# A change to a kernel

A Trainium2 kernel in Tile. Each change is traced through the code before it is run; then its result is given, and at the end why.

## The inputs

From the reference program:

~~~python
D_MODEL = 2048
BATCH = 1
SEQ = 256
DEPTH = 1
GLA_HEADS = 4
GLA_DK = D_MODEL // (2 * GLA_HEADS)
GLA_DV = D_MODEL // GLA_HEADS
GLA_RANK = 16
GLA_TAU = 16.0
GLA_CHUNK = 64
FOX_HEADS = 8
FOX_DH = 128
FOX_BLOCK = 128
D_FF = 5632
CONV_W = 3
PLE_DIM = 256
LN_EPS = 1e-5
RMS_EPS = 1e-6
ALPHA = (2 * DEPTH) ** 0.25
BETA = (8 * DEPTH) ** -0.25
GLA_QK = GLA_HEADS * GLA_DK
GLA_V = GLA_HEADS * GLA_DV
FOX_W = FOX_HEADS * FOX_DH
SPLITS = (GLA_QK, GLA_QK, GLA_V, GLA_V, GLA_RANK,
          FOX_W, FOX_W, FOX_W, FOX_HEADS,
          D_MODEL, D_MODEL)
N_IN = sum(SPLITS)
kernel_name = "hybrid_gla_fox_gated_merge_deepnorm"
_drawn_inputs = setup_inputs
def setup_inputs(seed: int = 0) -> dict:
    key = jax.random.key(seed)
    ks = jax.random.split(key, 24)
    f32 = jnp.float32
    def nrm(k, shape, scale):
        return jax.random.normal(k, shape, f32) * scale
    L = DEPTH
    return {
        "x": nrm(ks[0], (BATCH, SEQ, D_MODEL), 1.0),
        "p": nrm(ks[1], (DEPTH, BATCH, SEQ, PLE_DIM), 1.0),
        "w_in": nrm(ks[2], (L, D_MODEL, N_IN), D_MODEL ** -0.5),
        "w_gla_lr": nrm(ks[3], (L, GLA_RANK, GLA_QK), GLA_RANK ** -0.5),
        "b_gla_lr": nrm(ks[4], (L, GLA_QK), 0.1),
        "gla_norm_g": 1.0 + nrm(ks[5], (L, GLA_DV), 0.02),
        "b_forget": jax.random.uniform(ks[6], (L, FOX_HEADS), f32, 1.0, 5.0),
        "w_branch_gla": nrm(ks[7], (L, GLA_V, D_MODEL), GLA_V ** -0.5),
        "w_branch_fox": nrm(ks[8], (L, FOX_W, D_MODEL), FOX_W ** -0.5),
        "w_out": nrm(ks[9], (L, D_MODEL, D_MODEL), BETA * D_MODEL ** -0.5),
        "ln1_g": 1.0 + nrm(ks[10], (L, D_MODEL), 0.02),
        "ln1_b": nrm(ks[11], (L, D_MODEL), 0.02),
        "w_gate": nrm(ks[12], (L, D_MODEL, D_FF), D_MODEL ** -0.5),
        "w_up": nrm(ks[13], (L, D_MODEL, D_FF), D_MODEL ** -0.5),
        "conv_w": nrm(ks[14], (L, CONV_W, D_FF), CONV_W ** -0.5),
        "conv_b": nrm(ks[15], (L, D_FF), 0.02),
        "w_down": nrm(ks[16], (L, D_FF, D_MODEL), BETA * D_FF ** -0.5),
        "ln2_g": 1.0 + nrm(ks[17], (L, D_MODEL), 0.02),
        "ln2_b": nrm(ks[18], (L, D_MODEL), 0.02),
        "w_ple_gate": nrm(ks[19], (L, D_MODEL, D_MODEL), D_MODEL ** -0.5),
        "w_ple_proj": nrm(ks[20], (L, PLE_DIM, D_MODEL), BETA * PLE_DIM ** -0.5),
    }
def setup_inputs(seed=0):
    import zlib
    import numpy as np
    out = dict(_drawn_inputs(seed))
    spreads = {}
    factors = {'w_gla_lr': 3.426,
     'b_gla_lr': 8.0,
     'gla_norm_g': 8.0,
     'ln1_g': 2.847,
     'ln1_b': 2.868,
     'conv_b': 8.0,
     'ln2_g': 2.95,
     'ln2_b': 2.962}
    for name, (base, spread) in spreads.items():
        noise = np.random.default_rng([zlib.crc32(name.encode()), seed]).standard_normal(out[name].shape)
        drawn = base * np.exp(spread * noise) if base else spread * noise
        out[name] = __import__('jax').numpy.asarray(drawn.astype(out[name].dtype))
    for name, factor in factors.items():
        out[name] = (out[name] * factor).astype(out[name].dtype)
    return out
~~~

## The kernel

This version passes the check below. Lines that stand in the diff are not repeated here, as marked.

~~~python
from contextlib import ExitStack
import numpy as np
import concourse.bass as bass
import concourse.tile as tile
from concourse import mybir
from concourse._compat import with_exitstack
F32 = mybir.dt.float32
F32R = mybir.dt.float32r
U8 = mybir.dt.uint8
AF = mybir.ActivationFunctionType
ALU = mybir.AluOpType
AX = mybir.AxisListType
PSUM = bass.MemoryType.PSUM
DRAM = bass.MemoryType.DRAM
P = 128
D = 2048
S = 256
DFF = 5632
NF = DFF // P
H = 4
DK = 256
FH = 8
TAU = 16.0
ALPHA = 2 ** 0.25
# ... lines 25 to 37 stand in the diff
    ring = ctx.enter_context(tc.tile_pool(name="ring", bufs=4))
    big = ctx.enter_context(tc.tile_pool(name="big", bufs=15))
    sm = ctx.enter_context(tc.tile_pool(name="sm", bufs=2))
    early = ctx.enter_context(ExitStack())
    ec = early.enter_context(tc.tile_pool(name="ec", bufs=1))
    pmm = ctx.enter_context(tc.tile_pool(name="pmm", bufs=6, space=PSUM))
    pmx = ctx.enter_context(tc.tile_pool(name="pmx", bufs=2, space=PSUM))
    dr = ctx.enter_context(tc.tile_pool(name="dr", bufs=1, space=DRAM))
    def s8(shape, dt=F32, name=None):
        return big.tile(shape, dt, tag="S8", name=name)
    def t1(name):
        return sm.tile([P, 256], F32, tag="t1", bufs=6, name=name)
    def t2(name):
        return sm.tile([P, 512], F32, tag="t2", bufs=6, name=name)
    def mmtile(name):
        return pmm.tile([P, 512], F32, tag="mm", name=name)
    def mxtile(name):
        return pmx.tile([P, 512], F32, tag="mx", name=name)
    def copy(o, i, scale=1.0):
        nc.scalar.activation(o, i, AF.Copy, bias=0.0, scale=scale)
    ctx.enter_context(tc.manual_schedule(engines={mybir.EngineType.SP}))
    nc.scalar.preload_act_table_set("natural_log_exp_and_others")
    n_prep = [0]
    ready = {}
    def prep():
        u = n_prep[0]
        n_prep[0] += 1
        raw = ring.tile([P, 2048], F32, tag="raw", bufs=3, name=f"raw{u}")
        nc.sync.dma_start(raw, wu[u])
        his, los = [], []
        for h in range(2):
            src = raw[:, h * 1024:(h + 1) * 1024]
            hi = ring.tile([P, 1024], F32R, tag="hi", name=f"hi{u}_{h}")
            copy(hi, src)
            lo = ring.tile([P, 1024], F32R, tag="lo", name=f"lo{u}_{h}")
            nc.vector.tensor_tensor(lo, src, hi.bitcast(F32), ALU.subtract)
            his.append(hi)
            los.append(lo)
        ready[u] = (his, los)
    n_used = [0]
    NU = wu.shape[0]
    def unit():
        u = n_used[0]
        n_used[0] += 1
# ... lines 82 to 119 stand in the diff
            a = act[kt // 4]
            w0 = (hoff + i) * P
            nc.tensor.matmul(ps, lhsT=hi[i // 8 if hoff == 0 else 0][:, w0 % 1024:w0 % 1024 + P],
                             rhs=a[:, kt % 4, :], start=first and i == 0, stop=False)
            nc.tensor.matmul(ps[:, 256:512],
                             lhsT=lo[i // 8 if hoff == 0 else 0][:, w0 % 1024:w0 % 1024 + P],
                             rhs=a[:, kt % 4, 0:256], start=False, stop=last and i == n - 1)
    def comb(ps, o, scale=1.0, m=P):
        tmp = t1("tmp")
        copy(tmp[:m], ps[:m, 256:512], scale)
        if scale == 1.0:
            nc.vector.tensor_tensor(o, ps[:m, 0:256], tmp[:m], ALU.add)
# ... lines 132 to 152 stand in the diff
            while mixers:
                try:
                    next(mixers[0])
# ... lines 156 to 162 stand in the diff
        for i in range(main):
            hi, lo = unit()
            for j in range(2):
# ... lines 166 to 235 stand in the diff
                                 AF.Identity, scale=1.0,
                                 bias=chn[:, c_blr + 2 * h + c:c_blr + 2 * h + c + 1])
        g = t2("g")
        log_sigmoid(z, g, P, 512)
        nc.vector.tensor_tensor_scan(gb[:, h, :], reset, g, 0.0,
                                     ALU.mult, ALU.add)
    def gates_gen():
        for h in range(H):
            gla_gates(h)
            yield
# ... lines 246 to 252 stand in the diff
            ps = mmtile(f"ps{nm}{n}")
# ... lines 254 to 293 stand in the diff
            po = mxtile(f"po{h}")
            nc.tensor.matmul(po[:, 0:256], lhsT=fv[:, 0, h * P:h * P + P], rhs=pts[:, 0:256],
                             start=True, stop=False)
            nc.tensor.matmul(po[:, 128:256], lhsT=fv[:, 1, h * P:h * P + P],
                             rhs=pts[:, 256:384], start=False, stop=True)
            dst = ofT[h // 4][:, h % 4, :]
            copy(dst[:, 0:256], po[:, 0:256])
            nc.vector.tensor_tensor(dst[:, 256:512], po[:, 0:256],
                                    dst[:, 0:256].bitcast(F32), ALU.subtract)
            yield
    mixers.append(fox_gen())
    for nm, dst, sc in (("q", gq, 1.0 / 16.0), ("k", gk, 1.0)):
        for n in range(8):
            hi, lo = unit()
            ps = mmtile(f"ps{nm}{n}")
            w_unit(ps, hi, lo, xT, range(16), True, True)
            h, c = n // 2, n % 2
            comb(ps, dst[:, h, c * 256:c * 256 + 256], sc)
            pull(2)
    while mixers:
        pull(1)
    at = {}
    kq = s8([P, 4, 512], name="kq")
    nc.gpsimd.memset(kq, 0.0)
    kd, qd = [kq[:, i, :] for i in (0, 1)], [kq[:, i, :] for i in (2, 3)]
    at_all = s8([P, H, 384], name="at")
    nc.gpsimd.memset(at_all, 0.0)
    def a_gen():
        it = 0
        for h in range(H):
            q = gq[:, h, :]
            k = gk[:, h, :]
            b = gb[:, h, :]
            A = at[h] = at_all[:, h, :]
            for lev in range(9):
                if lev == 0:
                    kk, qq = k, q
                else:
                    L = 1 << lev
                    h2 = L // 2
                    kk, qq = kd[it % 2], qd[it % 2]
                    it += 1
                    v = lambda t: t.rearrange("p (n l) -> p n l", l=L)
                    e = t2("e")
                    mid = v(b)[:, :, h2 - 1:h2]
                    if lev < 8:
                        nc.vector.tensor_tensor(v(e), v(b), mid.broadcast_to([P, 512 // L, L]),
                                                ALU.subtract)
                        up = v(e)[:, :, h2:L]
                    else:
                        nc.vector.tensor_tensor(v(e)[:, :, 0:h2], v(b)[:, :, 0:h2],
                                                mid.broadcast_to([P, 2, h2]), ALU.subtract)
                        up = v(b)[:, :, h2:L]
                    nc.scalar.activation(v(e)[:, :, h2:L], up, AF.Exp, bias=0.0,
                                         scale=1.0 / TAU)
                    nc.scalar.activation(v(e)[:, :, 0:h2], v(e)[:, :, 0:h2], AF.Exp, bias=0.0,
                                         scale=-1.0 / TAU)
                    nc.vector.tensor_tensor(v(qq)[:, :, h2:L], v(q)[:, :, h2:L],
                                            v(e)[:, :, h2:L], ALU.mult)
                    nc.vector.tensor_tensor(v(kk)[:, :, 0:h2], v(k)[:, :, 0:h2],
                                            v(e)[:, :, 0:h2], ALU.mult)
                    yield
                pa = mxtile(f"pa{h}_{lev}")
                if lev < 8:
                    for t in range(2):
                        for c in range(2):
                            o = c * 256 + t * P
                            nc.tensor.matmul(pa[:, t * P:t * P + P], lhsT=kk[:, o:o + P],
                                             rhs=qq[:, o:o + P], start=c == 0, stop=c == 1)
                    nc.vector.copy_predicated(A[:, 0:256], mask[:, lev, :], pa[:, 0:256])
                else:
                    for c in range(2):
                        o = c * 256
                        nc.tensor.matmul(pa[:, 0:P], lhsT=kk[:, o:o + P],
                                         rhs=qq[:, o + P:o + 2 * P], start=c == 0, stop=c == 1)
                    copy(A[:, 256:384], pa[:, 0:P])
                yield
    mixers.append(a_gen())
    vg = [s8([P, 2, 2, 512], name=f"vg{h}") for h in range(H)]
    for nh in range(2):
        def ev_v(t, c, ps, nh=nh):
            copy(vg[2 * nh + c][:, 0, t, :], ps)
        x_half(f"gv{nh}", xT, 16, ev_v, pulls=2)
    for nh in range(2):
        def ev_r(t, c, ps, nh=nh):
            th = t2("th")
            nc.scalar.activation(th, ps, AF.Tanh, bias=0.0, scale=0.5)
            nc.vector.scalar_tensor_tensor(th, th, 1.0, ps, ALU.add, ALU.mult)
            nc.vector.scalar_tensor_tensor(vg[2 * nh + c][:, 1, t, :], th, 0.5, gnb,
                                           ALU.mult, ALU.mult)
        x_half(f"gr{nh}", xT, 16, ev_r, pulls=2)
    oT = [None] * H
    def o_gen():
        for h in range(H):
            oT[h] = s8([P, 4, 512], F32R, name=f"oT{h}")
            for t in range(2):
                po = mxtile(f"go{h}_{t}")
                if t == 0:
                    nc.tensor.matmul(po, lhsT=at[h][:, 0:128], rhs=vg[h][:, 0, 0, :],
                                     start=True, stop=True)
                else:
                    nc.tensor.matmul(po, lhsT=at[h][:, 256:384], rhs=vg[h][:, 0, 0, :],
                                     start=True, stop=False)
                    nc.tensor.matmul(po, lhsT=at[h][:, 128:256], rhs=vg[h][:, 0, 1, :],
                                     start=False, stop=True)
                sq = t2("sq")
                st = sm.tile([P, 2], F32, tag="gst", name="gst")
                nc.scalar.activation(sq, po, AF.Square, bias=0.0, scale=1.0,
                                     accum_out=st[:, 0:1])
                nc.vector.tensor_scalar(st[:, 0:1], st[:, 0:1], 1.0 / 512, RMS_EPS,
                                        ALU.mult, ALU.add)
                nc.gpsimd.tensor_tensor(st[:, 1:2], st[:, 0:1], mhalf, ALU.pow)
                og = t2("og")
                nc.vector.scalar_tensor_tensor(og, po, st[:, 1:2], vg[h][:, 1, t, :],
                                               ALU.mult, ALU.mult)
                yield
                pt = mxtile(f"gt{h}_{t}")
                for i in range(4):
# ... lines 412 to 419 stand in the diff
        copy(hi, p3)
        nc.vector.tensor_tensor(dst[:, :, 256 + t * P:256 + t * P + P], p3,
                                hi.bitcast(F32), ALU.subtract)
    mixers.append(o_gen())
    sg = [s8([P, 8, 256], name=f"sg{i}") for i in range(4)]
    for n in range(32):
        hi, lo = unit()
        ps = mmtile(f"psm{n}")
        w_unit(ps, hi, lo, xT, range(16), True, True)
        dst = sg[n // 8][:, n % 8, :]
        comb(ps, dst)
        nc.scalar.activation(dst, dst, AF.Tanh, bias=0.0, scale=0.5)
        pull(1)
    while mixers:
        pull(1)
    early.close()
    late = ctx.enter_context(tc.tile_pool(name="late", bufs=1))
    mT = [s8([P, 4, 512], F32R, name=f"mT{i}") for i in range(4)]
    fhl = None
    for n in range(16):
        hi, lo = unit()
        psa = mmtile(f"psa{n}")
        w_unit(psa, hi, lo, oT, range(16), True, True)
        if n % 2 == 0:
            fhl = unit()
        psb = mmtile(f"psb{n}")
        j = n % 2
        w_unit(psb, fhl[0][j:j + 1], fhl[1][j:j + 1], ofT, range(8), True, True)
        ya = t1("ya")
        yb = t1("yb")
        comb(psa, ya)
        comb(psb, yb)
        nc.vector.scalar_tensor_tensor(ya, sg[n // 8][:, n % 8, :], 1.0, ya,
                                       ALU.add, ALU.mult)
        nc.vector.scalar_tensor_tensor(yb, sg[2 + n // 8][:, n % 8, :], 1.0, yb,
                                       ALU.add, ALU.mult)
        nc.vector.tensor_tensor(ya, ya, yb, ALU.add)
        dst = mT[n // 4][:, n % 4, :]
        copy(dst[:, 0:256], ya, 0.5)
        nc.vector.scalar_tensor_tensor(dst[:, 256:512], ya, 0.5, dst[:, 0:256].bitcast(F32),
                                       ALU.mult, ALU.subtract)
    x1d = dr.tile([2, P, 2048], F32, name="x1d")
    ppd = dr.tile([2, P, 2048], F32, name="ppd")
    def ln_out(zs, stats, t, act_out, cg, cb, nm):
        z = zs[t]
        mv = sm.tile([P, 4], F32, tag="mv", name="mv")
        nc.vector.bn_aggr(mv[:, 0:2], stats[t])
        nc.vector.tensor_scalar(mv[:, 2:3], mv[:, 1:2], LN_EPS, None, ALU.add)
        nc.gpsimd.tensor_tensor(mv[:, 3:4], mv[:, 2:3], mhalf, ALU.pow)
        for g in range(4):
            zc = z[:, g * 512:g * 512 + 512]
            nc.vector.tensor_scalar(zc, zc, mv[:, 0:1], mv[:, 3:4], ALU.subtract, ALU.mult)
            pt = mxtile(f"pt{nm}{t}{g}")
            for i in range(4):
                nc.tensor.transpose(pt[:, i * P:i * P + P], zc[:, i * P:i * P + P], ident)
            y = t2("lny").rearrange("p (k t) -> p k t", t=P)
            for i in range(4):
                kt = 4 * g + i
                nc.scalar.activation(y[:, i, :], pt[:, i * P:i * P + P], AF.Identity,
                                     scale=chn[:, cg + kt:cg + kt + 1],
                                     bias=chn[:, cb + kt:cb + kt + 1])
            hi = act_out[g][:, :, t * P:t * P + P]
# ... lines 482 to 505 stand in the diff
    copy(pTs[:, :, 0:256], pT)
    nc.vector.tensor_tensor(pTs[:, :, 256:512], pT, pTs[:, :, 0:256].bitcast(F32), ALU.subtract)
    def ple_proj(half):
        hi, lo = unit()
        banks = [[mmtile(f"pp{half}{t}{c}") for c in range(2)] for t in range(2)]
        for kt in range(2):
            x_mm(banks, (hi[kt], lo[kt]), [pTs], kt, (0, 1), kt == 0, kt == 1)
        for t in range(2):
            for c in range(2):
# ... lines 515 to 533 stand in the diff
        nc.gpsimd.memset(gp[i][:, 0:2], 0.0)
    hT = [None] * 11
    for n in range(NF):
        if n % 4 == 0:
            hT[n // 4] = s8([P, 4, 512], F32R, name=f"hT{n // 4}")
        hi, lo = unit()
        psg = mmtile(f"psg{n}")
        w_unit(psg, hi, lo, x1T, range(16), True, True)
        g = gp[n % 2]
        comb(psg, g[:, 2:258])
        cw = [chn[:, c_cw + j * NF + n:c_cw + j * NF + n + 1] for j in range(3)]
        y = t1("yc")
        nc.vector.tensor_scalar(y, g[:, 2:258], cw[2], chn[:, c_cb + n:c_cb + n + 1],
                                ALU.mult, ALU.add)
        nc.vector.scalar_tensor_tensor(y, g[:, 1:257], cw[1], y, ALU.mult, ALU.add)
        nc.vector.scalar_tensor_tensor(y, g[:, 0:256], cw[0], y, ALU.mult, ALU.add)
        nc.scalar.activation(y, y, AF.Gelu_apprx_tanh, bias=0.0, scale=1.0)
        hi, lo = unit()
        psu = mmtile(f"psu{n}")
        w_unit(psu, hi, lo, x1T, range(16), True, True)
        u = t1("up")
        comb(psu, u)
        nc.vector.tensor_tensor(y, y, u, ALU.mult)
# ... lines 557 to 576 stand in the diff
            th = t2("tho")
            nc.scalar.activation(th, ps, AF.Tanh, bias=0.0, scale=0.5)
            nc.vector.scalar_tensor_tensor(th, th, 1.0, pp[t][:, o:o + 512], ALU.add, ALU.mult)
# ... lines 580 to 586 stand in the diff
    kt, nt = k // P, n // P
    per = 2048 // (kt * P)
    a = w.reshape(kt, P, nt // per, per, P).transpose(2, 1, 3, 0, 4)
    return a.reshape(nt // per, P, 2048)
def _xst(w):
    k, n = w.shape
    a = w.reshape(k // 256, 2, P, n // 1024, 1024).transpose(3, 0, 2, 1, 4)
    return a.reshape((k // 256) * (n // 1024), P, 2048)
def _chan(v):
    return v.reshape(-1, P).T
def _layout(i):
    w_in = i["w_in"][0]
    c = lambda nm, n: w_in[:, OFF[nm]:OFF[nm] + n]
    bg, bf = _wst(i["w_branch_gla"][0]), _wst(i["w_branch_fox"][0])
    br = []
    for n in range(16):
        br.append(bg[n:n + 1])
        if n % 2 == 0:
            br.append(bf[n // 2:n // 2 + 1])
# ... lines 606 to 625 stand in the diff
        + [_chan(i["conv_w"][0][j]) for j in range(3)] + [_chan(i["conv_b"][0])], 1)
    lng = np.stack([i["ln1_g"], i["ln1_b"], i["ln2_g"], i["ln2_b"]])
    s = np.arange(P)[:, None]
    t = np.arange(P)[None, :]
    masks = [s == t]
    for lev in range(1, 8):
        L = 1 << lev
# ... lines 633 to 644 stand in the diff
def kernel(**inputs):
    import concourse.bacc as _bacc
    from concourse.bass_utils import run_bass_kernel_spmd as _run
    host = _layout({k: np.asarray(v) for k, v in inputs.items()})
    nc = _bacc.Bacc("TRN2", target_bir_lowering=False, num_devices=1)
    arrays, args = {}, []
    for name, a in host.items():
        a = np.ascontiguousarray(a)
        arrays[f"in_{name}_dram"] = a
        args.append(nc.dram_tensor(f"in_{name}_dram", a.shape, mybir.dt.from_np(a.dtype),
                                   kind="ExternalInput").ap())
    o = nc.dram_tensor("out_0_dram", (2, P, D), F32, kind="ExternalOutput").ap()
    with tile.TileContext(nc) as tc:
        tile_block(tc, *args, o)
    r = _run(nc, [arrays], core_ids=[0])
    return r.results[0]["out_0_dram"].reshape(1, S, D)
~~~

## The check

Each version is built for the chip and then run in the instruction-level simulator with its race detector on. The run must end, and the outputs must be finite and agree with the reference within bounds. A version can fail by a data race, a semaphore race, a deadlock, NaN or inf, wrong values, a read of memory that it has not written, or a refusal by the build. The simulator fills memory that was never written with NaN and refuses most reads of bytes that still belong to an earlier tile. Tile gives a tile its slot at its first write; tiles of one tag take their slots in the order in which the code first writes them, while other ready work may be reordered; a deadlock over slots is found when the kernel is built.

## Change 1, to the kernel above

~~~diff
--- before.py
+++ after.py
@@ -25,13 +25,13 @@
 LN_EPS = 1e-5
 RMS_EPS = 1e-6
 NEG = -1.0e30
-MS = 72
-FROW = 32
-OROW = 64
+NS = 1048
+GROWS = 96
+FROWS = 104
 OFF = dict(gq=0, gk=1024, gv=2048, gr=4096, glr=6144, fq=6160, fk=7184, fv=8208,
            ff=9232, ma=9240, mb=11288)
 @with_exitstack
-def tile_block(ctx: ExitStack, tc: tile.TileContext, wu, wsm, xT_in, x_in, pT_in, wlr,
+def tile_block(ctx: ExitStack, tc: tile.TileContext, wu, wfv, xT_in, x_in, pT_in, wlr,
                chan, gnorm, lng, ident_in, mask_in, cmask_in, sel_in, out):
     nc = tc.nc
     cst = ctx.enter_context(tc.tile_pool(name="cst", bufs=1))
@@ -82,38 +82,40 @@
         while n_prep[0] < min(NU, u + 2):
             prep()
         return ready.pop(u)
-    xT = []
-    for g in range(4):
-        t = s8([P, 4, 512], F32R, name=f"xT{g}")
-        xT.append(t)
-    for g in range(4):
-        raw = ring.tile([P, 4, 256], F32, tag="raw", bufs=3, name=f"xraw{g}")
-        nc.sync.dma_start(raw, xT_in[:, 4 * g:4 * g + 4, :])
-        copy(xT[g][:, :, 0:256], raw)
-        nc.vector.tensor_tensor(xT[g][:, :, 256:512], raw,
-                                xT[g][:, :, 0:256].bitcast(F32), ALU.subtract)
+    xT = [s8([P, 4, 512], F32R, name=f"xT{g}") for g in range(4)]
+    def load_x(g, k0, k1):
+        for k in range(k0, k1, 2):
+            raw = t2("xraw").rearrange("p (k t) -> p k t", t=S)
+            nc.sync.dma_start(raw, xT_in[:, 4 * g + k:4 * g + k + 2, :])
+            copy(xT[g][:, k:k + 2, 0:256], raw)
+            nc.vector.tensor_tensor(xT[g][:, k:k + 2, 256:512], raw,
+                                    xT[g][:, k:k + 2, 0:256].bitcast(F32), ALU.subtract)
     chn = cst.tile([P, chan.shape[1]], F32, name="chn")
-    nc.sync.dma_start(chn, chan)
     c_blr, c_bf = 0, 8
     c_g1, c_b1, c_g2, c_b2 = 9, 25, 41, 57
     c_cw = 73
     c_cb = c_cw + 3 * NF
     ident = cst.tile([P, P], F32, name="ident")
-    nc.sync.dma_start(ident, ident_in)
     mask = ec.tile([P, 8, 256], U8, name="mask")
-    maskf = ring.tile([P, 8, P], F32, tag="raw", bufs=3, name="maskf")
-    nc.sync.dma_start(maskf, mask_in)
-    for t in range(2):
-        nc.gpsimd.tensor_copy(mask[:, :, t * P:t * P + P], maskf)
     cmask = ec.tile([P, 384], F32, name="cmask")
-    nc.sync.dma_start(cmask, cmask_in)
-    sel = ec.tile([MS, FH], F32, name="sel")
-    nc.sync.dma_start(sel, sel_in)
+    sel = ec.tile([FROWS, FH], F32, name="sel")
     gnb = ec.tile([P, 512], F32, name="gnb")
-    nc.sync.dma_start(gnb, gnorm.broadcast_to([P, 512]))
     reset = ec.tile([P, 512], F32, name="reset")
+    mhalf = cst.tile([P, 1], F32, name="mhalf")
+    nc.gpsimd.memset(mhalf, -0.5)
     nc.gpsimd.memset(reset, 1.0)
     nc.gpsimd.memset(reset.rearrange("p (a b) -> p a b", b=128)[:, :, 0:1], 0.0)
+    def load_consts():
+        nc.sync.dma_start(ident, ident_in)
+        nc.sync.dma_start(chn, chan)
+        nc.sync.dma_start(sel, sel_in)
+        nc.sync.dma_start(cmask, cmask_in)
+    def load_consts2():
+        nc.sync.dma_start(gnb, gnorm.broadcast_to([P, 512]))
+        maskf = ring.tile([P, 8, P], F32, tag="raw", bufs=3, name="maskf")
+        nc.sync.dma_start(maskf, mask_in)
+        for t in range(2):
+            nc.gpsimd.tensor_copy(mask[:, :, t * P:t * P + P], maskf)
     def w_unit(ps, hi, lo, act, kts, first, last, hoff=0):
         n = len(kts)
         for i, kt in enumerate(kts):
@@ -132,21 +134,16 @@
         else:
             nc.vector.scalar_tensor_tensor(o, ps[:m, 0:256], scale, tmp[:m],
                                            ALU.mult, ALU.add)
-    def x_mm(banks, w, act, kt, toks, first, last):
+    def x_mm(banks, w, act, kt, toks, first, last, cs=(0, 1)):
         hi, lo = w
         a = act[kt // 4]
         for t in toks:
             ah = a[:, kt % 4, t * P:t * P + P]
             al = a[:, kt % 4, 256 + t * P:256 + t * P + P]
-            for c in range(2):
-                nc.tensor.matmul(banks[t][c], lhsT=ah, rhs=hi[:, c * 512:c * 512 + 512],
-                                 start=first, stop=False)
-            for c in range(2):
-                nc.tensor.matmul(banks[t][c], lhsT=ah, rhs=lo[:, c * 512:c * 512 + 512],
-                                 start=False, stop=False)
-            for c in range(2):
-                nc.tensor.matmul(banks[t][c], lhsT=al, rhs=hi[:, c * 512:c * 512 + 512],
-                                 start=False, stop=last)
+            for i, (x, v) in enumerate(((ah, hi), (ah, lo), (al, hi))):
+                for c in cs:
+                    nc.tensor.matmul(banks[t][c], lhsT=x, rhs=v[:, c * 512:c * 512 + 512],
+                                     start=first and i == 0, stop=last and i == 2)
     mixers = []
     def pull(n):
         for _ in range(n):
@@ -156,7 +153,7 @@
                     break
                 except StopIteration:
                     mixers.pop(0)
-    def x_half(name, act, K, evac, pulls=1, split_tail=False):
+    def x_half(name, act, K, evac, pulls=0, split_tail=False, mid=None):
         banks = [[mmtile(f"{name}_{t}{c}") for c in range(2)] for t in range(2)]
         n = K // 2
         main = n - 2 if split_tail else n
@@ -166,70 +163,125 @@
                 kt = 2 * i + j
                 x_mm(banks, (hi[j], lo[j]), act, kt, (0, 1), kt == 0, kt == K - 1)
             pull(pulls)
+            if mid is not None and i == 4:
+                mid()
         if split_tail:
             us = [unit(), unit()]
             for t in range(2):
-                for i in range(2):
-                    hi, lo = us[i]
-                    for j in range(2):
-                        kt = 2 * (main + i) + j
-                        x_mm(banks, (hi[j], lo[j]), act, kt, (t,), False, kt == K - 1)
                 for c in range(2):
+                    for i in range(2):
+                        hi, lo = us[i]
+                        for j in range(2):
+                            kt = 2 * (main + i) + j
+                            x_mm(banks, (hi[j], lo[j]), act, kt, (t,), False, kt == K - 1, (c,))
                     evac(t, c, banks[t][c])
             return
         for t in range(2):
             for c in range(2):
                 evac(t, c, banks[t][c])
-    smr = ring.tile([P, 16, MS], F32, tag="raw", bufs=3, name="smr")
-    nc.sync.dma_start(smr, wsm)
-    smh, sml = [], []
-    for h in range(2):
-        src = smr[:, 8 * h:8 * h + 8, :]
-        hi = ring.tile([P, 8, MS], F32R, tag="hi", name=f"smh{h}")
-        copy(hi, src)
-        lo = ring.tile([P, 8, MS], F32R, tag="lo", name=f"sml{h}")
-        nc.vector.tensor_tensor(lo, src, hi.bitcast(F32), ALU.subtract)
-        smh.append(hi)
-        sml.append(lo)
-    ps = mmtile("ps_sm")
-    for kt in range(16):
-        a = xT[kt // 4]
-        nc.tensor.matmul(ps[:MS], lhsT=smh[kt // 8][:, kt % 8, :], rhs=a[:, kt % 4, :],
-                         start=kt == 0, stop=False)
-        nc.tensor.matmul(ps[:MS, 256:512], lhsT=sml[kt // 8][:, kt % 8, :],
-                         rhs=a[:, kt % 4, 0:256], start=False, stop=kt == 15)
-    smT = t1("smT")[:MS]
-    comb(ps, smT, m=MS)
-    wlrt = s8([16, 1024], name="wlrt")
-    nc.sync.dma_start(wlrt, wlr)
     def log_sigmoid(z, o, m, n):
         az = t2("az")
         nc.scalar.activation(az[:m, :n], z, AF.Abs, bias=0.0, scale=1.0)
         nc.scalar.activation(az[:m, :n], az[:m, :n], AF.Exp, bias=0.0, scale=-1.0)
         nc.scalar.activation(az[:m, :n], az[:m, :n], AF.Ln, bias=1.0, scale=1.0)
         nc.vector.scalar_tensor_tensor(o, z, 0.0, az[:m, :n], ALU.min, ALU.subtract)
-    fL = ec.tile([MS, 256], F32, name="fL")
-    fR = ec.tile([MS, 256], F32, name="fR")
-    nc.gpsimd.memset(fL, 0.0)
+    fv = s8([P, 2, 1024], name="fv")
+    fch = ((0, 352), (352, 352), (704, 344))
+    fbk = [[mmtile(f"fv_{t}{c}") for c in range(3)] for t in range(2)]
+    def fv_prep(u):
+        raw = ring.tile([P, 2, NS], F32, tag="raw", bufs=3, name=f"fvraw{u}")
+        his, los = [], []
+        for h in range(2):
+            if u == 0:
+                nc.sync.dma_start(raw[:, h, :], wfv[u, :, h, :])
+            elif h == 0:
+                nc.sync.dma_start(raw, wfv[u])
+            hi = ring.tile([P, NS], F32R, tag="hi", name=f"fvhi{u}_{h}")
+            copy(hi, raw[:, h, :])
+            lo = ring.tile([P, NS], F32R, tag="lo", name=f"fvlo{u}_{h}")
+            nc.vector.tensor_tensor(lo, raw[:, h, :], hi.bitcast(F32), ALU.subtract)
+            his.append(hi)
+            los.append(lo)
+        return his, los
+    load_x(0, 0, 2)
+    fvu = [fv_prep(0)]
+    load_x(0, 2, 4)
+    fvu.append(fv_prep(1))
+    load_x(1, 0, 4)
+    for u in range(8):
+        hi, lo = fvu[u]
+        for j in range(2):
+            kt = 2 * u + j
+            a = xT[kt // 4][:, kt % 4, :]
+            for t in range(2):
+                ah, al = a[:, t * P:t * P + P], a[:, 256 + t * P:256 + t * P + P]
+                for i, (w, x) in enumerate(((hi[j], ah), (lo[j], ah), (hi[j], al))):
+                    for c, (o, n) in enumerate(fch):
+                        nc.tensor.matmul(fbk[t][c][:, 0:n], lhsT=x, rhs=w[:, o:o + n],
+                                         start=kt == 0 and i == 0, stop=kt == 15 and i == 2)
+        if u + 2 < 8:
+            fvu.append(fv_prep(u + 2))
+        if u == 1:
+            load_x(2, 0, 4)
+        elif u == 2:
+            load_x(3, 0, 4)
+        elif u == 4:
+            load_consts()
+    wraw = s8([GROWS, 1024], name="wraw")
+    nc.gpsimd.memset(wraw, 0.0)
+    for i in range(3):
+        nc.sync.dma_start(wraw[32 * i:32 * i + 16], wlr)
+    wS = s8([GROWS, 1024], F32R, name="wS")
+    copy(wS, wraw)
+    nc.vector.tensor_tensor(wS[64:80], wraw[64:80], wS[64:80].bitcast(F32), ALU.subtract)
+    smp = mxtile("smp")
+    for t in range(2):
+        tk = t1("smtok")
+        nc.gpsimd.memset(tk, 0.0)
+        for i in range(3):
+            copy(tk[:, 32 * i:32 * i + 16], fbk[t][2][:, 320:336])
+        for i in range(4):
+            copy(tk[:, P + 32 * i:P + 32 * i + 8], fbk[t][2][:, 336:344])
+        nc.tensor.transpose(smp[:GROWS, t * P:t * P + P], tk[:, 0:GROWS], ident)
+        nc.tensor.transpose(smp[:FROWS, 256 + t * P:256 + t * P + P], tk[:, P:P + FROWS], ident)
+    for t in range(2):
+        for c, (o, n) in enumerate(fch):
+            n = min(n, 1024 - o)
+            copy(fv[:, t, o:o + n], fbk[t][c][:, 0:n])
+    fg = s8([P, 5, 256], F32R, name="fg")
+    gS = fg[:GROWS, 0, :]
+    copy(gS, smp[:GROWS, 0:256])
+    nc.vector.tensor_tensor(gS[32:48], smp[32:48, 0:256], gS[32:48].bitcast(F32), ALU.subtract)
+    fLb, fR = t1("fLb")[:FROWS], ec.tile([FROWS, 256], F32, name="fR")
+    fL, ch = fg[:FROWS, 1, :], fg[:FROWS, 2, :]
+    nc.gpsimd.memset(fLb, 0.0)
+    nc.gpsimd.memset(fLb[0:8], 1.0)
+    nc.gpsimd.memset(fLb[96:104], 1.0)
+    nc.vector.tensor_copy(fL, fLb)
     nc.gpsimd.memset(fR, 0.0)
-    nc.gpsimd.memset(fL[OROW:OROW + 8], 1.0)
-    nc.gpsimd.memset(fR[FROW:FROW + 8], 1.0)
-    zf = t2("zf")
-    nc.vector.tensor_scalar(zf[:MS, :256], smT, chn[:MS, c_bf:c_bf + 1], None, ALU.add)
-    log_sigmoid(zf[:MS, :256], zf[:MS, 256:512], MS, 256)
+    nc.gpsimd.memset(fR[32:40], 1.0)
+    nc.gpsimd.memset(fR[64:72], 1.0)
+    zf = t2("zf")[:FROWS]
+    nc.vector.tensor_scalar(zf[:, :256], smp[:FROWS, 256:512], chn[:FROWS, c_bf:c_bf + 1],
+                            None, ALU.add)
+    log_sigmoid(zf[:, :256], zf[:, 256:512], FROWS, 256)
     ones = t1("ones")
     nc.gpsimd.memset(ones, 1.0)
-    nc.vector.tensor_tensor_scan(zf[:MS, :256], ones[:MS], zf[:MS, 256:512], 0.0,
+    nc.vector.tensor_tensor_scan(zf[:, :256], ones[:FROWS], zf[:, 256:512], 0.0,
                                  ALU.mult, ALU.add)
-    nc.vector.tensor_copy(fL[FROW:FROW + 8], zf[FROW:FROW + 8, :256])
-    nc.vector.tensor_scalar(fR[OROW:OROW + 8], zf[OROW:OROW + 8, :256], -1.0, None, ALU.mult)
+    copy(ch, zf[:, :256])
+    chf = ch.bitcast(F32)
+    copy(fL[32:40], zf[32:40, :256])
+    nc.vector.tensor_tensor(fL[64:72], zf[64:72, :256], chf[64:72], ALU.subtract)
+    nc.vector.tensor_scalar(fR[96:104], chf[96:104], -1.0, None, ALU.mult)
+    nc.vector.tensor_tensor(fR[0:8], chf[0:8], zf[0:8, :256], ALU.subtract)
     gq, gk, gb = [s8([P, H, 512], name=n) for n in ("gq", "gk", "gb")]
     def gla_gates(h):
         psg = mxtile(f"psg{h}")
         for c in range(2):
             n = (2 * h + c) * P
-            nc.tensor.matmul(psg[:, c * 256:c * 256 + 256], lhsT=wlrt[:, n:n + P],
-                             rhs=smT[0:16, :], start=True, stop=True)
+            nc.tensor.matmul(psg[:, c * 256:c * 256 + 256], lhsT=wS[:, n:n + P],
+                             rhs=gS, start=True, stop=True)
         z = t2("z")
         for c in range(2):
             nc.scalar.activation(z[:, c * 256:c * 256 + 256], psg[:, c * 256:c * 256 + 256],
@@ -246,7 +298,7 @@
     mixers.append(gates_gen())
     fq = s8([P, 8, 256], name="fq")
     fk = s8([P, 8, 256], name="fk")
-    fv = s8([P, 2, 1024], name="fv")
+    load_consts2()
     for nm, dst, sc in (("fq", fq, P ** -0.5), ("fk", fk, 1.0)):
         for n in range(8):
             hi, lo = unit()
@@ -254,40 +306,37 @@
             w_unit(ps, hi, lo, xT, range(16), True, True)
             comb(ps, dst[:, n, :], sc)
             pull(1)
-    def ev_fv(t, c, ps):
-        copy(fv[:, t, c * 512:c * 512 + 512], ps)
-    x_half("fv", xT, 16, ev_fv)
     while mixers:
         pull(1)
     nc.scalar.preload_act_table_set("exp_and_others")
     ofT = [s8([P, 4, 512], F32R, name=f"ofT{i}") for i in range(2)]
     def fox_gen():
         for h in range(FH):
-            rh = t1("rh")[:MS]
+            rh = fg[:FROWS, 3 + h % 2, :]
             nc.vector.tensor_scalar(rh, fR, sel[:, h:h + 1], None, ALU.mult)
             pl = mxtile(f"pl{h}")
-            for t, (o, n) in enumerate(((0, 128), (128, 256))):
+            for t, (o, n) in enumerate(((256, 128), (0, 256))):
+                nc.tensor.matmul(pl[:, o:o + 256], lhsT=fL[:, t * P:t * P + P], rhs=rh,
+                                 start=True, stop=False)
                 nc.tensor.matmul(pl[:, o:o + n], lhsT=fq[:, h, t * P:t * P + P],
-                                 rhs=fk[:, h, 0:n], start=True, stop=False)
-                nc.tensor.matmul(pl[:, o:o + n], lhsT=fL[:, t * P:t * P + P],
-                                 rhs=rh[:, 0:n], start=False, stop=True)
+                                 rhs=fk[:, h, 0:n], start=False, stop=True)
             lg = t2("lg")[:, 0:384]
             nc.vector.tensor_tensor(lg, pl[:, 0:384], cmask, ALU.add)
             st = sm.tile([P, 8], F32, tag="fst", name="fst")
-            nc.vector.tensor_reduce(st[:, 0:1], lg[:, 0:128], AX.X, ALU.max, negate=True)
-            nc.vector.tensor_reduce(st[:, 1:2], lg[:, 128:384], AX.X, ALU.max, negate=True)
+            nc.vector.tensor_reduce(st[:, 0:1], lg[:, 256:384], AX.X, ALU.max, negate=True)
+            nc.vector.tensor_reduce(st[:, 1:2], lg[:, 0:256], AX.X, ALU.max, negate=True)
             yield
-            for t, (o, n) in enumerate(((0, 128), (128, 256))):
+            for t, (o, n) in enumerate(((256, 128), (0, 256))):
                 nc.scalar.activation(lg[:, o:o + n], lg[:, o:o + n], AF.Exp,
                                      bias=st[:, t:t + 1], scale=1.0,
                                      accum_out=st[:, 2 + t:3 + t])
             nc.vector.reciprocal(st[:, 4:6], st[:, 2:4])
-            for t, (o, n) in enumerate(((0, 128), (128, 256))):
+            for t, (o, n) in enumerate(((256, 128), (0, 256))):
                 nc.vector.tensor_scalar(lg[:, o:o + n], lg[:, o:o + n], st[:, 4 + t:5 + t],
                                         None, ALU.mult)
             pt = mxtile(f"pt{h}")
-            for i in range(3):
-                nc.tensor.transpose(pt[:, i * P:i * P + P], lg[:, i * P:i * P + P], ident)
+            for i, d in enumerate((1, 2, 0)):
+                nc.tensor.transpose(pt[:, d * P:d * P + P], lg[:, i * P:i * P + P], ident)
             pts = t2("pts")[:, 0:384]
             copy(pts, pt[:, 0:384])
             yield
@@ -412,8 +461,6 @@
                     nc.tensor.transpose(pt[:, i * P:i * P + P], og[:, i * P:i * P + P], ident)
                 split_T(pt, oT[h], t)
                 yield
-    mhalf = cst.tile([P, 1], F32, name="mhalf")
-    nc.gpsimd.memset(mhalf, -0.5)
     def split_T(pt, dst, t):
         p3 = pt.rearrange("p (k t) -> p k t", t=P)
         hi = dst[:, :, t * P:t * P + P]
@@ -482,24 +529,28 @@
             copy(hi, y)
             nc.vector.tensor_tensor(act_out[g][:, :, 256 + t * P:256 + t * P + P], y,
                                     hi.bitcast(F32), ALU.subtract)
-    def residual(name, act, K, xres, zs, stats):
+    def residual(name, act, K, zs, stats, mid):
         for nh in range(2):
             def ev(t, c, ps, nh=nh):
                 g = 2 * nh + c
                 zc = zs[t][:, g * 512:g * 512 + 512]
-                nc.vector.scalar_tensor_tensor(zc, xres[t][:, g * 512:g * 512 + 512], ALPHA,
-                                               ps, ALU.mult, ALU.add)
+                nc.vector.scalar_tensor_tensor(zc, zc, ALPHA, ps, ALU.mult, ALU.add)
                 nc.vector.bn_stats(stats[t][:, g, :], zc)
-            x_half(f"{name}{nh}", act, K, ev, pulls=0, split_tail=nh == 1)
-    def affine(zs, li, keep):
-        gb_ = [s8([P, 2048], name=f"lnb{li}{i}") for i in range(2)]
-        for i in range(2):
-            nc.sync.dma_start(gb_[i], lng[2 * li + i].broadcast_to([P, 2048]))
+            x_half(f"{name}{nh}", act, K, ev, split_tail=nh == 1, mid=mid if nh == 0 else None)
+    def affine(zs, gb_, after):
         for t in range(2):
             for g in range(4):
                 zc = zs[t][:, g * 512:g * 512 + 512]
                 nc.vector.tensor_tensor(zc, zc, gb_[0][:, g * 512:g * 512 + 512], ALU.mult)
+                yield
                 nc.vector.tensor_tensor(zc, zc, gb_[1][:, g * 512:g * 512 + 512], ALU.add)
+                yield
+            after(t)
+    def load_gain(li):
+        gb_ = [s8([P, 2048], name=f"lnb{li}{i}") for i in range(2)]
+        for i in range(2):
+            nc.sync.dma_start(gb_[i], lng[2 * li + i].broadcast_to([P, 2048]))
+        return gb_
     pTs = late.tile([P, 2, 512], F32R, name="pTs")
     pT = t2("pTr").rearrange("p (k t) -> p k t", t=S)
     nc.sync.dma_start(pT, pT_in)
@@ -515,19 +566,19 @@
                 o = t2("ppo")
                 copy(o, banks[t][c])
                 nc.gpsimd.dma_start(ppd[t, :, half * 1024 + c * 512:half * 1024 + c * 512 + 512], o)
-    xr = [s8([P, 2048], name=f"xr{t}") for t in range(2)]
     z1 = [s8([P, 2048], name=f"z1{t}") for t in range(2)]
     st1 = [sm.tile([P, 4, 6], F32, tag=f"st1{t}", bufs=1, name=f"st1{t}") for t in range(2)]
-    for t in range(2):
-        nc.sync.dma_start(xr[t], x_in[t])
-    residual("wo", mT, 16, xr, z1, st1)
+    gain = [None, None]
+    def mid1():
+        for t in range(2):
+            nc.sync.dma_start(z1[t], x_in[t])
+        gain[0] = load_gain(0)
+    residual("wo", mT, 16, z1, st1, mid1)
     x1T = [s8([P, 4, 512], F32R, name=f"x1T{g}") for g in range(4)]
+    ple_proj(0)
     for t in range(2):
         ln_out(z1, st1, t, x1T, c_g1, c_b1, "l1")
-    ple_proj(0)
-    affine(z1, 0, True)
-    for t in range(2):
-        nc.gpsimd.dma_start(x1d[t], z1[t])
+    mixers.append(affine(z1, gain[0], lambda t: nc.gpsimd.dma_start(x1d[t], z1[t])))
     nc.scalar.preload_act_table_set("gelu_apprx_tanh_and_others")
     gp = [late.tile([P, 258], F32, name=f"gp{i}") for i in range(2)]
     for i in range(2):
@@ -557,20 +608,23 @@
         dst = hT[n // 4][:, n % 4, :]
         copy(dst[:, 0:256], y)
         nc.vector.tensor_tensor(dst[:, 256:512], y, dst[:, 0:256].bitcast(F32), ALU.subtract)
-    x1 = [s8([P, 2048], name=f"x1{t}") for t in range(2)]
+        pull(1)
     z2 = [s8([P, 2048], name=f"z2{t}") for t in range(2)]
     st2 = [sm.tile([P, 4, 6], F32, tag=f"st2{t}", bufs=1, name=f"st2{t}") for t in range(2)]
-    for t in range(2):
-        nc.sync.dma_start(x1[t], x1d[t])
-    residual("dn", hT, NF, x1, z2, st2)
+    def mid2():
+        for t in range(2):
+            nc.sync.dma_start(z2[t], x1d[t])
+        gain[1] = load_gain(1)
+    residual("dn", hT, NF, z2, st2, mid2)
     x2T = [s8([P, 4, 512], F32R, name=f"x2T{g}") for g in range(4)]
+    ple_proj(1)
     for t in range(2):
         ln_out(z2, st2, t, x2T, c_g2, c_b2, "l2")
-    ple_proj(1)
-    affine(z2, 1, False)
+    mixers.append(affine(z2, gain[1], lambda t: None))
     pp = [s8([P, 2048], name=f"pps{t}") for t in range(2)]
-    for t in range(2):
-        nc.sync.dma_start(pp[t], ppd[t])
+    def mid3():
+        for t in range(2):
+            nc.sync.dma_start(pp[t], ppd[t])
     for nh in range(2):
         def ev_o(t, c, ps, nh=nh):
             o = nh * 1024 + c * 512
@@ -580,7 +634,8 @@
             r = t2("res")
             nc.vector.scalar_tensor_tensor(r, th, 0.5, z2[t][:, o:o + 512], ALU.mult, ALU.add)
             nc.sync.dma_start(out[t, :, o:o + 512], r)
-        x_half(f"pg{nh}", x2T, 16, ev_o, pulls=0, split_tail=nh == 1)
+        x_half(f"pg{nh}", x2T, 16, ev_o, pulls=3, split_tail=nh == 1,
+               mid=mid3 if nh == 0 else None)
     assert n_used[0] == NU, (n_used[0], NU)
 def _wst(w):
     k, n = w.shape
@@ -606,20 +661,17 @@
     gu = np.stack([_wst(i["w_gate"][0]), _wst(i["w_up"][0])], 1).reshape(2 * NF, P, 2048)
     pj = _xst(i["w_ple_proj"][0])
     wu = np.concatenate(
-        [_wst(c("fq", 1024)), _wst(c("fk", 1024)), _xst(c("fv", 1024)), _wst(c("gq", 1024)),
+        [_wst(c("fq", 1024)), _wst(c("fk", 1024)), _wst(c("gq", 1024)),
          _wst(c("gk", 1024)), _xst(c("gv", 2048)), _xst(c("gr", 2048)),
          _wst(c("ma", 2048)), _wst(c("mb", 2048))] + br
         + [_xst(i["w_out"][0]), pj[0:1], gu, _xst(i["w_down"][0]), pj[1:2],
            _xst(i["w_ple_gate"][0])], 0)
-    ws = np.zeros((D, MS), np.float32)
-    ws[:, 0:16] = c("glr", 16)
-    ws[:, FROW:FROW + 8] = c("ff", 8)
-    ws[:, OROW:OROW + 8] = c("ff", 8)
-    wsm = ws.reshape(16, P, MS).transpose(1, 0, 2)
+    wfv = np.concatenate([c("fv", 1024), c("glr", 16), c("ff", 8)], 1)
+    wfv = wfv.reshape(8, 2, P, NS).transpose(0, 2, 1, 3)
     x = i["x"][0]
     bfo = np.zeros((P, 1), np.float32)
-    bfo[FROW:FROW + 8, 0] = i["b_forget"][0]
-    bfo[OROW:OROW + 8, 0] = i["b_forget"][0]
+    for r in range(0, P, 32):
+        bfo[r:r + 8, 0] = i["b_forget"][0]
     chan = np.concatenate(
         [_chan(i["b_gla_lr"][0]), bfo, _chan(i["ln1_g"][0]), _chan(i["ln1_b"][0]),
          _chan(i["ln2_g"][0]), _chan(i["ln2_b"][0])]
@@ -633,12 +685,11 @@
         masks.append((s // L == t // L) & (s % L < L // 2) & (t % L >= L // 2))
     mask = np.stack(masks, 1).astype(np.float32)
     caus = np.where(np.arange(P)[None, :] <= np.arange(P)[:, None], 0.0, NEG).astype(np.float32)
-    cmask = np.concatenate([caus, np.zeros((P, P), np.float32), caus], 1)
-    sel = np.zeros((MS, FH), np.float32)
+    cmask = np.concatenate([np.zeros((P, P), np.float32), caus, caus], 1)
+    sel = np.zeros((FROWS, FH), np.float32)
     for h in range(FH):
-        sel[FROW + h, h] = 1.0
-        sel[OROW + h, h] = 1.0
-    return dict(wu=wu, wsm=wsm, xT=x.T.reshape(16, P, S).transpose(1, 0, 2),
+        sel[h::32, h] = 1.0
+    return dict(wu=wu, wfv=wfv, xT=x.T.reshape(16, P, S).transpose(1, 0, 2),
                 x=x.reshape(2, P, D), pT=i["p"][0, 0].T.reshape(2, P, S).transpose(1, 0, 2),
                 wlr=i["w_gla_lr"][0], chan=chan, gnorm=i["gla_norm_g"], lng=lng,
                 ident=np.eye(P, dtype=np.float32), mask=mask, cmask=cmask, sel=sel)
~~~

### Trace

1. Hunks in order.
 - Constants: `NS = 1048`, `GROWS = 96`, `FROWS = 104`; parameter `wsm` becomes `wfv`.
 - xT loads go through `t2` tiles in `load_x`; constant loads move into two functions; `mhalf` moves up.
 - `x_mm` gains `cs`; `x_half` gains `mid`, and its split tail is reordered.
 - The fv projection and the small projections merge into six `mm` banks. `wraw`, `wS`, `fg` are new S8 tiles; `smp` is a new mx tile; `fL` is now F32R.
 - Fox logits are laid out as columns 256:384 for t=0 and 0:256 for t=1.
 - The residual works in place in `z`; `affine` becomes a mixer; `ple_proj` moves before `ln_out`.
 - Host: `wfv`, `bfo`, `cmask`, `sel`, and `wu` without fv.

2. Host against device. `wfv.reshape(8, 2, P, NS).transpose(0, 2, 1, 3)` gives [8,128,2,1048], so `wfv[u, :, h, :]` is kt = 2u+h, as the loop uses it. The returned dict order is wu, wfv, xT, x, pT, wlr, chan and so on, which is the signature's order. The fv block leaves `wu` and its 8 `unit()` calls leave too, so the order is fq, fk, gq, gk.

3. PSUM for fv. `fbk` is 2×3 = 6 tiles in a pool of 6, one bank each. Chunks 352+352+344 = 1048, each under 512 columns. `start` is true only for kt=0, i=0, once per bank; `stop` comes at kt=15, i=2. Each bank holds one group, so no other group's clear hits it. In bank 2, columns 320:336 are 1024..1039 (glr) and 336:344 are ff. The fv copy takes min(344, 320) = 320 columns. The next `mmtile` is first written after these banks are read, and those reads depend on nothing later.

4. Is xT loaded before use? u=0 needs kt 0,1: `load_x(0, 0, 2)`. u=1 needs 2,3: `load_x(0, 2, 4)`. u=2,3 use group 1. Group 2 is loaded after u=1 and used at u=4; group 3 is loaded after u=2 and used at u=6. A t2 tile of 512 holds 2×256, matching the two-kt DMA. Every read follows its write.

5. Ring slots. At the start two units hold four hi and four lo slots. `fv_prep(2)` is written after unit 0's matmuls in the code, so the slots can free. Raw has 3 slots and at most unit u+2 is in preparation. Could the SP order block here? For ring slots its DMAs wait on earlier conversions.

6. Space, since the ring slots grow. In bytes per partition:
 - big 15×8192 = 122880.
 - ring 3×8384 + 8×4192 = 58688.
 - sm 6×1024 + 6×2048 = 18432, plus about 576 of small tiles.
 - cst 512 + 1024 + 32 = 1568.
 - ec 2048+1536+32+2048+2048+1024 = 8736.
 
 The sum is 210880. The Trainium skill's SBUF page gives 224 − 16 = 208 KiB, or 212992, so 2112 bytes remain. `late` needs about 6208 and replaces ec. The old total by the same sum was 320 bytes less.

7. Gate path. `tk` is zeroed, then glr fills columns 0:16, 32:48, 64:80 and ff fills 128+{0,32,64,96}, 8 columns each; the last ends at 232. The transposes give `smp[:96]` and `smp[:104]`, complete with zeros. They pack into one bank; nothing accumulates, so bit clearing costs nothing. `wraw` is zeroed before its three DMAs, so rows 16:32, 48:64, 80:96 are zero, not NaN. `gS` rows are hi, lo, hi; `wS` rows are hi, hi, lo. The product is hi·hi + lo·hi + hi·lo, the intended split. `wS[64:80]` takes both SBUF inputs at partition 64; `gS[32:48]` takes one PSUM and one SBUF input. GpSimd never touches `smp`.

8. Forget path. Is every row of `fL` and `fR` written? Both come from full zero fills of 104 rows. `bfo` is set at 0, 32, 64, 96, and so is ff, so all four row groups hold the same cumulative sum. Pairs are: rows 32: hi·1; rows 64: lo·1; rows 96: 1·(−hi); rows 0: 1·(ch − zf) = 1·(−lo). The sum is F[q] − F[k]. `sel[h::32, h]` picks h, h+32, h+64, h+96, all below 104 for h ≤ 7. `fR[0:8]` and `fL[64:72]` each take their two SBUF inputs from one quadrant.

9. Fox logits in one bank. t=0: the bias matmul starts on 256:512, then fq·fk adds on 256:384. t=1: start on 0:256 clears the bank's bits, but the first group is finished and its data stays. Then 0:256 accumulates. Columns 384:512 hold bias only, and `pl[:, 0:384]` is all that is read. Every column's first write is covered by a start.
 `cmask` is [0, caus, caus]: t=1 keys 0..127, t=1 keys 128..255, t=0 keys 0..127. The reductions use 256:384 for st0 and 0:256 for st1. Transposes send blocks 0,1,2 to d = 1,2,0, giving `pts` = t0k0, t1k0, t1k1, as the `po` matmuls expect. `rh` alternates planes 3 and 4 of `fg`; the overlap is tracked through the tile.

10. S8 counts against 15.
 - Early: xT 4, wraw, wS, fv, fg, gq, gk, gb, fq, fk = 13, with ofT 15. wraw and wS finish with the gates, so later tiles find room.
 - a_gen and v: xT 4, gq, gk, gb, ofT 2, kq, at, vg 4 = 15; fv, fg, fq, fk end with the fox mixer, which is drained first.
 - wo: mT 4, z1 2, lnb 2, x1T 4 = 12.
 - FFN: x1T 4 + z1 2 + lnb 2 = 8. `affine` has 16 yields and finishes on the pull at n=16; by then hT has 5 tiles, 13 in all. Later x1T 4 + hT 11 = 15.
 - dn: hT 11, z2 2, lnb 2 = 15 exactly. x1T is released after n=43, and its release does not wait on the SP loads of z2 and lnb. x2T follows hT's end.
 
 No cycle appears.

11. In-place residual. `mid` runs at i == 4; the nh=0 calls have main = 8 or 22, so it always fires before `evac`. `z1` is loaded from `x_in`, `z2` from `x1d`. `x1d[t]` is written by `after(t)`, issued by n=16, before `mid2`. `pp` loads in mid3, after both `ple_proj` halves wrote `ppd`. Units still run wo, pj0, gu, dn, pj1, gate.

12. Does `ev_o` see the affine result? Pulls are 3 per unit over 8 units = 24, at least 17, before the first evac of `pg0`. Affine also follows the transposes of `ln_out` in code order, so x2T receives the un-affined normal form, as `chn` requires.

13. Split tail. For each (t, c), the four kt values run with `first=False` and stop at K−1. Two units hold all four hi slots while a third is prepared. Its copy waits for matmuls which depend only on those two units and earlier banks; other ACT work can be scheduled around it. Evac of one bank runs beside matmuls into another bank.

14. Weighing. No certain fault was found. The riskiest new access is the bias matmul over `pl[:, o:o + 256]` sharing a bank with the second group; it closes because the (256,128) group ends before `start=True` at o=0 and only `pl[:, 0:384]` is read. What remains are the exact 15-slot fit and the 2 KiB space margin. The forecast is a pass.

Verdict before the run: it passes the check (chance of passing: 86 in 100).

### Result

The version passed the check.

## Why change 1 passed

A near version was refused by the build:

~~~text
ValueError: Not enough space for pool "ec" with 10.53125 kb per partition, max_allocated=0 in MemoryType.SB. There was 7.4375 kb per partition left
  Pool allocated at kernel.py:42
  line 709, in kernel: tile_block(tc, *args, o)
~~~

From that version to this one:

~~~diff
--- before.py
+++ after.py
@@ -249,9 +249,10 @@
             n = min(n, 1024 - o)
             copy(fv[:, t, o:o + n], fbk[t][c][:, 0:n])
-    gS = ec.tile([GROWS, 256], F32R, name="gS")
+    fg = s8([P, 5, 256], F32R, name="fg")
+    gS = fg[:GROWS, 0, :]
     copy(gS, smp[:GROWS, 0:256])
     nc.vector.tensor_tensor(gS[32:48], smp[32:48, 0:256], gS[32:48].bitcast(F32), ALU.subtract)
     fLb, fR = t1("fLb")[:FROWS], ec.tile([FROWS, 256], F32, name="fR")
-    fL = ec.tile([FROWS, 256], F32R, name="fL")
+    fL, ch = fg[:FROWS, 1, :], fg[:FROWS, 2, :]
     nc.gpsimd.memset(fLb, 0.0)
     nc.gpsimd.memset(fLb[0:8], 1.0)
@@ -269,5 +270,4 @@
     nc.vector.tensor_tensor_scan(zf[:, :256], ones[:FROWS], zf[:, 256:512], 0.0,
                                  ALU.mult, ALU.add)
-    ch = sm.tile([FROWS, 256], F32R, tag="ch", bufs=1, name="ch")
     copy(ch, zf[:, :256])
     chf = ch.bitcast(F32)
@@ -313,5 +313,5 @@
     def fox_gen():
         for h in range(FH):
-            rh = sm.tile([FROWS, 256], F32R, tag="rh", name="rh")
+            rh = fg[:FROWS, 3 + h % 2, :]
             nc.vector.tensor_scalar(rh, fR, sel[:, h:h + 1], None, ALU.mult)
             pl = mxtile(f"pl{h}")
~~~

SBUF space was the place where this could most easily break. The wider `NS` buffers in `ring` cost 1344 bytes per partition.

The near version kept `gS` and `fL` in `ec` (10784 bytes, the message's 10.53125 kb) and `ch` and two `rh` buffers in `sm` (3072 bytes). The message left only 7.4375 kb for `ec`.

The line `fg = s8([P, 5, 256], F32R, name="fg")` puts all five planes (5120 bytes) in one existing 8192-byte S8 slot. `ec` falls to 8736 bytes (8.53125 kb) and 3 kb leave `sm`. By the message's figures, 10.4375 kb is then free and 1952 bytes remain. The deciding rule comes from the message: a pool must fit in the bytes left.

The move costs a slot, and `bufs=15` still holds it: 13 tiles before fox (xT 4, wraw, wS, fv, fg, gq, gk, gb, fq, fk), and 15 with `ofT` even if none were freed. `rh = fg[:FROWS, 3 + h % 2, :]` keeps the two-way rotation, ordered by Tile's tracking of accesses.

In the fox bank, the group at 256 ends before `start=True` at 0. By the Trainium skill's page "PSUM — Partial Sum Buffer", that start clears bits and not data, so the finished sums survive.

On a chip. No chip run of this version is shown, and a pass in the simulator leaves that open.

The trace in hindsight. The forecast was right. Step 6 decided it, with step 10 for the slots and step 9 for the shared bank.

Step 6 says "2112 bytes remain". The near version's message implies 10.4375 − 8.53125 kb, which is 1952 bytes. The missing 160 bytes are not explained by printed lines. Its sum of 210880 and the 320-byte growth recount correctly.

Step 12 says "x2T receives the un-affined normal form". The transposes read that form, but `ln_out` then applies `scale=chn[...]` and `bias=chn[...]`, so x2T holds affined values.

The result settles both doubts left in step 14, the 15-slot fit and the space margin.

To carry over. When a change widens ring buffers or adds small persistent tiles, add up every pool in bytes before the last SBUF pool opens. If small tiles are packed into a shared-tag slot, recount the live slots of that tag.
